# A change to a kernel

A Trainium2 kernel in raw Bass. Each change is traced through the code before it is run; then its result is given, and at the end why.

## The inputs

From the reference program:

~~~python
D_MODEL = 1024
BATCH = 1
SEQ = 256
DEPTH = 2
DEC_BATCH = 8
DEC_SEQ = 1
PAST_LEN = 1024
PAGE_SIZE = 128
BRANCH_W = D_MODEL // 2
HEAD_DIM = 64
ROPE_THETA = 500000.0
EPS = 1e-6
NEG = -1e30
FORCE = 1e9
Q_BLOCK = 128
HG_HEADS = 4
HG_K = BRANCH_W // HG_HEADS
HG_V = BRANCH_W // HG_HEADS
HG_CHUNK = 64
DSA_HEADS = BRANCH_W // HEAD_DIM
DSA_KV_HEADS = 2
IDX_HEADS = 8
IDX_DIM = 64
DSA_TOPK = 256
NSA_HEADS = BRANCH_W // HEAD_DIM
NSA_KV_HEADS = 2
CMP_BLOCK = 32
CMP_STRIDE = 16
CMP_HIDDEN = HEAD_DIM
SEL_BLOCK = 64
SEL_TOPN = 16
WINDOW = 512
DSA_KV_W = DSA_KV_HEADS * HEAD_DIM
NSA_KV_W = NSA_KV_HEADS * HEAD_DIM
IN_SPLITS = (
    HG_HEADS * HG_K, HG_HEADS * HG_K, HG_HEADS * HG_V, BRANCH_W,
    DSA_HEADS * HEAD_DIM, DSA_KV_W, DSA_KV_W, IDX_HEADS * IDX_DIM, IDX_DIM, IDX_HEADS, BRANCH_W,
    NSA_HEADS * HEAD_DIM, NSA_KV_W, NSA_KV_W, NSA_KV_W, NSA_KV_W, NSA_KV_W, NSA_KV_W, NSA_HEADS * 3, BRANCH_W,
    D_MODEL, D_MODEL, D_MODEL,
)
def setup_inputs(seed: int = 0) -> dict:
    key = jax.random.key(seed)
    ks = jax.random.split(key, 20)
    nrm = lambda k, shape, scale: scale * jax.random.normal(k, shape, jnp.float32)
    n_pages = PAST_LEN // PAGE_SIZE
    n_used = DEC_BATCH * n_pages
    n_phys = n_used + (n_used + 3) // 4
    page_table = jax.random.permutation(ks[2], n_phys)[:n_used].reshape(DEC_BATCH, n_pages).astype(jnp.int32)
    wc = min(WINDOW, PAST_LEN)
    return {
        'x_prompt': nrm(ks[0], (BATCH, SEQ, D_MODEL), 1.0),
        'x_sample': nrm(ks[1], (DEC_BATCH, DEC_SEQ, D_MODEL), 1.0),
        'cache_kv': nrm(ks[3], (DEPTH, n_phys, PAGE_SIZE, CACHE_W), 1.0),
        'page_table': page_table,
        'state_win': nrm(ks[4], (DEPTH, DEC_BATCH, wc, WIN_W), 1.0),
        'state_hgrn': nrm(ks[5], (DEPTH, DEC_BATCH, HG_HEADS, HG_K, HG_V), 0.3),
        'norm_g': 1.0 + nrm(ks[6], (DEPTH, D_MODEL), 0.02),
        'w_in': nrm(ks[7], (DEPTH, D_MODEL, IN_COLS), D_MODEL ** -0.5),
        'hgrn_lb_logits': nrm(ks[8], (DEPTH, HG_HEADS * HG_K), 0.5),
        'hgrn_onorm_g': 1.0 + nrm(ks[9], (DEPTH, HG_HEADS * HG_V), 0.02),
        'dsa_qk_norm_g': 1.0 + nrm(ks[10], (DEPTH, 2, HEAD_DIM), 0.02),
        'dsa_idx_k_norm_g': 1.0 + nrm(ks[11], (DEPTH, IDX_DIM), 0.02),
        'nsa_qk_norm_g': 1.0 + nrm(ks[12], (DEPTH, 4, HEAD_DIM), 0.02),
        'nsa_cmp_pe': nrm(ks[13], (DEPTH, 2, CMP_BLOCK, HEAD_DIM), 0.1),
        'nsa_cmp_w1': nrm(ks[14], (DEPTH, 2, CMP_BLOCK * HEAD_DIM, CMP_HIDDEN), (CMP_BLOCK * HEAD_DIM) ** -0.5),
        'nsa_cmp_b1': nrm(ks[15], (DEPTH, 2, CMP_HIDDEN), 0.01),
        'nsa_cmp_w2': nrm(ks[16], (DEPTH, 2, CMP_HIDDEN, HEAD_DIM), CMP_HIDDEN ** -0.5),
        'w_branch': nrm(ks[17], (DEPTH, 3, BRANCH_W, D_MODEL), BRANCH_W ** -0.5),
        'w_out': nrm(ks[18], (DEPTH, D_MODEL, D_MODEL), D_MODEL ** -0.5),
    }
def setup_inputs(seed=0):
    import zlib
    import numpy as np
    out = dict(_drawn_inputs(seed))
    spreads = {}
    factors = {'hgrn_onorm_g': 5.776,
     'dsa_qk_norm_g': 7.088,
     'dsa_idx_k_norm_g': 6.094,
     'nsa_qk_norm_g': 4.405,
     'nsa_cmp_pe': 5.228,
     'nsa_cmp_b1': 43.758}
    for name, (base, spread) in spreads.items():
        noise = np.random.default_rng([zlib.crc32(name.encode()), seed]).standard_normal(out[name].shape)
        drawn = base * np.exp(spread * noise) if base else spread * noise
        out[name] = jnp.asarray(drawn.astype(out[name].dtype))
    for name, factor in factors.items():
        out[name] = (out[name] * factor).astype(out[name].dtype)
    return out
~~~

## The kernel

This version passes the check below. Parts that the changes do not touch are left out, as marked.

~~~python
import numpy as np
import concourse.bass as bass
from concourse import mybir
from contextlib import ExitStack
F32 = mybir.dt.float32
I32 = mybir.dt.int32
ALU = mybir.AluOpType
ACT = mybir.ActivationFunctionType
AXX = mybir.AxisListType.X
D = 1024
LP = 256
NS = 8
LT = LP + NS
# ... lines 14 to 18 left out
HD = 64
NH = 8
KD = D // 128
TOPK_P, TOPK_S = 64, 256
CB, CS = 32, 16
# ... lines 24 to 44 left out
def _pair(name, col, z, g, kind="T"):
    segs = [(col + 128 * g, 128), (col + 256 + 128 * g, 128)]
    return (name, segs, [(kind, z + 2 * g, 0, 128), (kind, z + 2 * g + 1, 128, 128)])
SLABS = [
# ... lines 49 to 71 left out
SQUARES = {GROUPS[n][0] + i: (b, i, n) for n, b in (("k", 0), ("dq", 1), ("nq", 0)) for i in range(GROUPS[n][1])}
# ... lines 73 to 82 stand in the diff
NSLOT = 3
# ... lines 84 to 89 left out
SLOT_AT, SLOT_USES, SLOT_DMAS = {}, [0] * NSLOT, [0] * NSLOT
for _i, _n in enumerate(STREAM):
# ... lines 92 to 94 left out
    SLOT_AT[_n] = (_s, SLOT_USES[_s], SLOT_DMAS[_s])
JOB_AT, LAST_JOB, NJOB = {}, {}, 0
for _n in FRONT + BACK + GATES:
    if _n in SLAB_OF:
        for _j, _job in enumerate(SLAB_OF[_n][2]):
            JOB_AT[_n, _j] = NJOB
            NJOB += 2 if _job[0] == "V" else 1
# ... lines 102 to 108 stand in the diff
_off = 0
for _name, _w in (("ident", 128), ("head_ones", 128), ("ones", 128), ("rot", 128), ("cos", LT), ("sin", LT),
# ... lines 111 to 169 left out
def hybrid_step(nc, x_prompt, x_sample, cache_kv, page_table, state_win, state_hgrn, norm_g, w_in,
# ... lines 171 to 174 left out
    with ctx:
        def sb(name, shape, dt=F32):
            return ctx.enter_context(nc.sbuf_tensor(name, shape, dt))
        def sem(name):
            return ctx.enter_context(nc.semaphore(name))
# ... lines 180 to 182 left out
        hT = sb("hT", [128, KD, LT])
# ... lines 184 to 190 left out
        work = sb("work", [NS, PAST + 8])
        top8 = sb("top8", [128, 8])
        kn = sb("kn", [128, 3, NS])
        vn = sb("vn", [NS, 3, 128])
# ... lines 195 to 204 stand in the diff
        lbl = sb("lbl", [128, DEPTH + 1, 4])
        lb = sb("lb", [128, 4])
        lb1 = sb("lb1", [128, 4])
        pt = sb("pt", [1, NS * NPG], I32)
# ... lines 209 to 216 stand in the diff
            assert off + n <= ARENA, (off, shape)
            v = arena[0:rows, off:off + n]
            if len(shape) == 2:
                v = v.rearrange("p (a b) -> p a b", a=shape[0])
            if len(shape) == 3:
                v = v.rearrange("p (a b c) -> p a b c", a=shape[0], b=shape[1])
            if len(shape) == 4:
                v = v.rearrange("p (a b c d) -> p a b c d", a=shape[0], b=shape[1], c=shape[2])
            return v
        Z = at(0, NZ, LT)
        row = at(7392, 3, CW)
# ... lines 228 to 247 left out
        S = at(14112, NS, 4, 128)
# ... lines 249 to 286 left out
        SS = at(20480, PAST + 8)
# ... lines 288 to 296 stand in the diff
        rstd = at(23500, LT)
# ... lines 298 to 300 left out
        ident, head_ones, ones, rot = K("ident"), K("head_ones"), K("ones"), K("rot")
        lvl = K("levels").rearrange("p (l t) -> p l t", l=8).bitcast(I32)
        causal = K("causal")
        ps = ctx.enter_context(nc.psum_tensor("ps", [128, 8, 512], F32))
        all_steps = []
        class Steps:
            def __init__(self, name, steps, lead=0):
                self.sem, self.steps, self.done, self.lead = sem(name), list(steps), 0, lead
                self.n = len(self.steps)
                all_steps.append(self)
            def __call__(self, r, step):
                return r * self.n + (self.steps.index(step) + 1 + self.lead * self.n)
            def before(self, r, step):
                assert self.lead
                return r * self.n + (self.steps.index(step) + 1)
            def mark(self, step):
                assert self.steps[self.done % len(self.steps)] == step, (step, self.steps, self.done)
                self.done += 1
                return 1
        consts_in, x_in, pages_in, small_in = sem("consts_in"), sem("x_in"), sem("pages_in"), sem("small_in")
        w1_in = sem("w1_in")
        S_in, gsel_in, v_in = sem("S_in"), sem("gsel_in"), [sem(f"v_in{i}") for i in range(2)]
        slab_in = [sem(f"slab_in{i}") for i in range(NSLOT)]
# ... lines 324 to 336 left out
        norm_p = Steps("norm_p", ["small", "sum"])
# ... lines 338 to 355 left out
        hg_v = Steps("hg_v", ["f", "d 0", "a diag"] + sum([[f"d {i + 1}"] * (i < 8) + [f"m {i}"]
# ... lines 357 to 362 stand in the diff
                                                                 for a in range(3)], []))
        at_v = Steps("at_v", ["s 000", "s 001", "y0", "s 010", "s 011"] + [f"n 0{t}{g}" for t, g in GH]
                     + sum([sum([[f"s {a + 1}{t}{g}" for g in range(2)] * (a < 2) + [f"ev {a}{t}"] for t in range(2)], [])
                            + [f"n {a + 1}{t}{g}" for t, g in GH] * (a < 2) for a in range(3)], []))
        cp_p = Steps("cp_p", ["h 0", "h 1", "out 0", "out 1", "s", "t", "o"] + [f"gb {i}" for i in range(12)])
        cp_v = Steps("cp_v", ["sum 0", "sum 1", "s", "n", "nb", "ev"] + [f"gb {i}" for i in range(12)]
# ... lines 369 to 374 left out
        dc_p = Steps("dc_p", sum([[f"h {g}", f"w {g}"] for g in GR[:-1]], [])
                     + ["h 3", "new", "w 3", "s cmp", "t cmp", "imp", "group imp", "PT", "oT"])
        dc_v = Steps("dc_v", [f"sum {g}" for g in GR] + ["s cmp", "n cmp", "ptx cmp", "imp", "drop", "masked", "new p", "scaled", "ev"])
        dc_a = Steps("dc_a", sum([[f"hb {g}", f"hid {g}", f"c {g}"] for g in GR[:-1]], []) + ["scores", "hb 3", "hid 3", "c 3"]
# ... lines 379 to 387 stand in the diff
        sinb = lambda n: K("sin").unsqueeze(1).to_broadcast([128, n, LT])
        halves = (slice(0, HD), slice(HD, 128))
# ... lines 390 to 395 left out
        def slab_view(name):
            slot = SLOT_AT[name][0]
            k = 4 if name[0] == "b" else KD
            return slab[:, slot, :].rearrange("p (k c) -> p k c", k=k)
# ... lines 400 to 461 left out
        def _(sp):
# ... lines 463 to 465 left out
# ... lines 466 to 477 stand in the diff
            sp.wait_ge(init_done, 2)
            small_loads(0)
            for l in range(DEPTH):
                l1 = bass.ds(l, 1)
                def send(name):
                    slot = SLOT_AT[name][0]
                    at_ = STREAM.index(name)
                    if l and at_ < NSLOT:
                        sp.wait_ge(ga_p.sem, ga_p(l - 1, LAST_USE[LAST_IN_SLOT[slot]]))
                    if at_ >= NSLOT:
# ... lines 488 to 493 stand in the diff
                        sp.dma_start(dst, src).then_inc(slab_in[slot], 16)
                for name in FRONT:
                    if name in SLAB_OF:
                        send(name)
# ... lines 498 to 516 left out
                for h in range(4):
                    sp.dma_start(S[:, :, h, :], state_hgrn[l1, :, h].rearrange("a s k v -> k (a s) v")).then_inc(S_in, 16)
                for name in GATES[3:] + STREAM[len(SLABS):len(SLABS) + 3]:
                    send(name)
                for kv in range(2):
# ... lines 522 to 533 stand in the diff
# ... lines 534 to 536 left out
# ... lines 537 to 543 stand in the diff
# ... lines 544 to 552 left out
# ... lines 553 to 558 stand in the diff
            pool.wait_ge(pages_in, 16)
            pages = page_numbers(pool, 1)
            for l in range(DEPTH):
                l1 = bass.ds(l, 1)
# ... lines 563 to 569 left out
                for t in range(2):
                    pool.dma_start(one(p_rows[l1, 0, t * 128:t * 128 + 128, :]), row[:, t, :]).then_inc(rows_out, 16)
                    pool.dma_start(one(p_win[l1, 0, t * 128:t * 128 + 128, :]), wrow[:, t, :]).then_inc(rows_out, 16)
                pool.dma_start(one(s_rows[l1, :, 0, :]), row[0:NS, 2, :]).then_inc(rows_out, 16)
                pool.dma_start(one(s_win[l1, :, WIN - 1, :]), wrow[0:NS, 2, :]).then_inc(rows_out, 16)
                pool.dma_start(s_win[l1, :, 0:WIN - 1, :].rearrange("a s w c -> (a s) w c"),
                               state_win[l1, :, 1:WIN, :].rearrange("a s w c -> (a s) w c")).then_inc(win_out, 16)
                pool.wait_ge(hg_a.sem, hg_a(l, "sfin"))
                pool.dma_start(p_hgrn[l1, 0].rearrange("a h k v -> k (a h) v"), cb[:, :, 0:128]).then_inc(hg_out, 16)
                pool.wait_ge(hg_v.sem, hg_v(l, "sn 1"))
                pool.dma_start(s_hgrn[l1].rearrange("a s h k v -> k (a s) h v"), S[:, :, :, :]).then_inc(hs_out, 16)
                for u, h2 in enumerate(halves):
                    for kv, z in enumerate((Z_NCK, Z_NCV)):
                        for g, h in enumerate(halves):
                            nc.gpsimd.tensor_copy(XP[h2, kv, :, g * NPB:(g + 1) * NPB],
# ... lines 585 to 594 stand in the diff
# ... lines 595 to 605 left out
        def _(pe):
            mm = nc.tensor.matmul
            pe.wait_ge(first_in, 16)
# ... lines 609 to 619 stand in the diff
                if k == KD - 1:
                    last.then_inc(norm_p.sem, norm_p.mark("sum"))
            pe.wait_ge(x_in, 48)
            for k in range(KD):
# ... lines 624 to 626 left out
                nc.tensor.transpose(ps[:, k, LP:LT], xsr[:, c], ident[0:NS, 0:NS]).then_inc(nx_p.sem, nx_p.mark(f"xT {k}"))
# ... lines 628 to 632 left out
            for l in range(DEPTH):
                def project(name, only=None):
                    slot, use, dmas = SLOT_AT[name]
# ... lines 636 to 668 left out
                def group(step):
                    kind, name = step.split()
# ... lines 671 to 716 left out
                for h in range(NH):
                    if h >= 2:
                        pe.wait_ge(pidx_a.sem, pidx_a(l, f"relu {h - 2}"))
                    r, j, bank = halves[h // 4], h % 4, 4 + h % 2
# ... lines 721 to 753 left out
                for i in range(2):
# ... lines 755 to 760 stand in the diff
# ... lines 761 to 820 left out
                def outer(i):
                    for h in range(4):
                        last = mm(ps[:, (2, 3, 6, 7)[h], :], HK[eight[h], :], VD[eight[h], 4 * i:4 * i + 4, :], start=True, stop=True)
                    last.then_inc(hg_p.sem, hg_p.mark(f"kv {i}"))
                pe.wait_ge(hg_v.sem, hg_v(l, "vd"))
# ... lines 826 to 831 stand in the diff
# ... lines 832 to 834 left out
                def scores(a, t):
                    _, zq, zk = attn[a]
                    for j in range(4):
                        for g, r in enumerate(halves):
# ... lines 839 to 841 left out
                            else:
# ... lines 843 to 855 stand in the diff
                                    last = nc.tensor.transpose(ps[:, (g, 2 + 2 * g + kb)[t], j * 128:j * 128 + 128], x[:, j, kb * 128:kb * 128 + 128], ident)
                            last.then_inc(at_p.sem, at_p.mark(f"t {a}{t}{g}"))
                        pe.wait_ge(at_a.sem, at_a(l, f"pt {a}{t}1"))
                        if a < 2:
# ... lines 860 to 876 stand in the diff
                last.then_inc(cp_p.sem, cp_p.mark("out 0"))
                pe.wait_ge(cp_a.sem, cp_a(l, "hid 1"))
# ... lines 879 to 898 stand in the diff
                pe.wait_ge(cp_v.sem, cp_v(l, "nb"))
                for i in range(12):
# ... lines 901 to 906 stand in the diff
                    pe.wait_ge(pg_a.sem, pg_a(l, f"K {w}"))
                    first, end = s == 0, s == NS - 1
                    if j < 4:
                        for a, h in enumerate(halves):
# ... lines 911 to 918 left out
                def compress(g, part):
                    kv = part // 2
# ... lines 921 to 975 left out
# ... lines 976 to 986 stand in the diff
                mm(ps[halves[1], 3, 0:NSEL], PTc[0:NCS, :], K("cover", NCS), start=True, stop=True).then_inc(dc_p.sem, dc_p.mark("imp"))
# ... lines 988 to 990 left out
# ... lines 991 to 996 stand in the diff
                for i in range(4):
# ... lines 998 to 1003 stand in the diff
# ... lines 1004 to 1006 left out
                for b in range(NS):
# ... lines 1008 to 1012 left out
# ... lines 1013 to 1044 stand in the diff
                                last = mm(ps[:, d % 4, 0:LT], v[:, j, dd * 128:dd * 128 + 128], Y[:, a, j, :], start=(j == 0), stop=(j == 3))
                            last.then_inc(ga_p.sem, ga_p.mark(f"b {a} {d}"))
                pe.wait_ge(ga_v.sem, ga_v(l, "b 2 7"))
# ... lines 1048 to 1078 left out
        def _(act):
            A = nc.scalar.activation
# ... lines 1081 to 1086 left out
            for l in range(DEPTH):
# ... lines 1088 to 1090 left out
                act.wait_ge(norm_p.sem, norm_p(l, "sum"))
# ... lines 1092 to 1181 left out
                A(RI.rearrange("p (b c) -> p b c", b=2), ps[0:ROWS, 6:8, :], ACT.Relu).then_inc(sidx_a.sem, sidx_a.mark("relu"))
                evacuate("hi1")
# ... lines 1184 to 1189 stand in the diff
                for i in range(9):
                    act.wait_ge(hg_v.sem, hg_v(l, f"d {i}"))
                    A(DE[i % 2], DE[i % 2], ACT.Exp).then_inc(hg_a.sem, hg_a.mark(f"e {i}"))
# ... lines 1193 to 1214 left out
                act.wait_ge(hg_p.sem, hg_p(l, "odT"))
# ... lines 1216 to 1221 stand in the diff
                A(hsq[:, 2, :], ps[:, 1, 0:352], ACT.Ln, scale=1.0 / 128, bias=epsb[:, :]).then_inc(hg_a.sem, hg_a.mark("ln ss"))
                act.drain()
                A(HSQ, HSQ, ACT.Exp, scale=-0.5).then_inc(hg_a.sem, hg_a.mark("rs"))
                def exps(a):
                    for t, g in GH:
                        act.wait_ge(at_v.sem, at_v(l, f"s {a}{t}{g}"))
                        x = SX[t][:, g, :].rearrange("p (j s) -> p j s", j=4)
                        c = 8 * t + 4 * g
# ... lines 1230 to 1235 stand in the diff
                        act.wait_ge(at_p.sem, at_p(l, f"t {a}{t}{g}"))
                        if a:
                            act.wait_ge(at_p.sem, at_p(l, f"o {a - 1}{t}"))
                        elif t:
# ... lines 1240 to 1246 left out
                for kv in range(2):
                    act.wait_ge(cp_p.sem, cp_p(l, f"h {kv}"))
                    copy(hB[:, kv, :], ps[HD:128, kv, 0:2 * NPB + 2]).then_inc(cp_a.sem, cp_a.mark(f"hb {kv}"))
                silu_gates(slice(2, 3))
# ... lines 1251 to 1256 stand in the diff
                        last = copy(ckP[:, 0:NCP], ps[:, 4, 0:NCP])
# ... lines 1258 to 1268 stand in the diff
                def hidden(g):
                    act.wait_ge(dc_v.sem, dc_v(l, f"sum {g}"))
                    for kv in range(2):
                        last = A(hid[:, kv].rearrange("p g b n -> p (g b) n"), hsd[:, 4 * kv:4 * kv + 4, :], ACT.Silu, bias=hbias[0:HD, kv:kv + 1])
# ... lines 1273 to 1277 left out
                for w in range(NW):
                    s, j = w // NU, w % NU
                    act.wait_ge(pg_p.sem, pg_p(l, f"T {w}"))
# ... lines 1281 to 1286 stand in the diff
                        for u in range(2):
# ... lines 1288 to 1296 left out
                copy(SS[:, 0:PAST].rearrange("p (b c) -> p b c", b=2), ps[:, 0:2, :], SCALE)
# ... lines 1298 to 1326 stand in the diff
        @block.vector
        def _(ve):
            TT, TS, STT, TC = nc.vector.tensor_tensor, nc.vector.tensor_scalar, nc.vector.scalar_tensor_tensor, nc.vector.tensor_copy
# ... lines 1330 to 1338 left out
            for k in range(KD):
                ve.wait_ge(nx_p.sem, nx_p(0, f"xT {k}"))
# ... lines 1341 to 1350 stand in the diff
                ve.wait_ge(consts_in, 16)
# ... lines 1352 to 1362 left out
            for l in range(DEPTH):
                ve.wait_ge(norm_a.sem, norm_a(l, "rstd"))
                for k in range(KD):
                    STT(hT[:, k, :], xT[:, k, :], gx[:, k:k + 1], rstd, ALU.mult, ALU.mult).then_inc(norm_v.sem, norm_v.mark(f"hT {k}"))
# ... lines 1367 to 1595 left out
                ve.drain().then_inc(cp_v.sem, cp_v.mark("ev"))
# ... lines 1597 to 1711 left out
                ve.wait_ge(dx_p.sem, dx_p(l, f"x {NS - 1}"))
# ... lines 1713 to 1727 left out
# ... lines 1728 to 1740 stand in the diff
                for d in range(KD):
                    ve.wait_ge(ga_p.sem, ga_p(l, f"o {d}"))
# ... lines 1743 to 1745 left out
                if l == DEPTH - 1:
                    for t in range(2):
                        ve.wait_ge(y_p.sem, y_p(0, f"y {4 * t + 3}"))
                        TC(xr[:, 1, t * 512:t * 512 + 512], ps[:, 6 + t, :]).then_inc(y_v.sem, y_v.mark(f"y {t}"))
                    ve.wait_ge(y_p.sem, y_p(0, "ys"))
                    TC(xsr.rearrange("p (b c) -> p b c", b=2), ps[0:NS, 0:2, :]).then_inc(y_v.sem, y_v.mark("ys"))
# ... lines 1752 to 1780 left out
~~~

## The check

Each version is built for the chip and then run in the instruction-level simulator with its race detector on. The run must end, and the outputs must be finite and agree with the reference within bounds. A version can fail by a data race, a semaphore race, a deadlock, NaN or inf, wrong values, a read of memory that it has not written, or a refusal by the build. The simulator fills memory that was never written with NaN and refuses most reads of bytes that still belong to an earlier tile.

## Change 1, to the kernel above

~~~diff
--- before.py
+++ after.py
@@ -73,10 +73,9 @@
 BACK = ["hf0", "hf1", "hq0", "hq1", "hi0", "hi1"]
 GATES = ["g00", "g01", "g10", "g11", "g20", "g21"]
 GATE_JOBS = [(n, j) for n in GATES for j in range(2)]
-GATE_SLABS = []
-for _a in range(3):
-    GATE_SLABS += [(f"m{_a}{i}", "mix", _a, i) for i in range(4)]
-    GATE_SLABS += [(f"b{_a}{i}", "branch", _a, i) for i in range(2)]
+GATE_SLABS = [(f"m{_a}{i}", "mix", _a, i) for _a in range(3) for i in range(4)]
+GATE_SLABS += [(f"b{_a}{i}", "branch", _a, i) for _a in range(3) for i in range(2)]
+NMIX = 3 * KD
 OUT_SLABS = [(f"o{i}", "out", 0, i) for i in range(4)]
 SLAB_OF = {s[0]: s for s in SLABS}
 STREAM = ([n for n in FRONT + BACK + GATES if n in SLAB_OF] + [s[0] for s in GATE_SLABS] + [s[0] for s in OUT_SLABS])
@@ -102,7 +101,7 @@
         LAST_JOB[_n] = NJOB
 LAST_USE = {}
 for _n, _kind, _a, _i in GATE_SLABS + OUT_SLABS:
-    LAST_USE[_n] = {"mix": f"m {_a} {2 * _i + 1}", "branch": f"b {_a} {4 * _i + 3}",
+    LAST_USE[_n] = {"mix": f"m {8 * _a + 2 * _i + 1}", "branch": f"b {_a} {4 * _i + 3}",
                     "out": f"o {2 * _i + 1}"}[_kind]
 LAST_IN_SLOT = {SLOT_AT[_n][0]: _n for _n in STREAM}
 CONST = {}
@@ -195,10 +194,10 @@
         gbs = sb("gbs", [128, 12, NS])
         gx = sb("gx", [128, KD])
         gains = sb("gains", [128, 7])
-        gains_row = sb("gains_row", [8, HD])
-        norm_row = sb("norm_row", [KD, 128])
+        small_row = sb("small_row", [128, 128])
+        gains_row, norm_row = small_row[64:71, 0:HD], small_row[32:32 + KD, :]
+        pe_row = small_row[0:CB, :].rearrange("p (a d) -> p a d", a=2)
         gho = sb("gho", [128, 4])
-        pe_row = sb("pe_row", [CB, 2, HD])
         peT = sb("peT", [128, 2, CB])
         b1 = sb("b1", [128, 2])
         hbias = sb("hbias", [128, 2])
@@ -209,8 +208,8 @@
         st = sb("st", [128, 64])
         spare = sb("spare", [128, 1])
         epsb = sb("epsb", [128, 1])
-        sa = sb("sa", [128, 64])
-        ARENA = 30472
+        sa = sb("sa", [128, 48])
+        ARENA = 30680
         arena = sb("arena", [128, ARENA])
         def at(off, *shape, rows=128):
             n = int(np.prod(shape))
@@ -288,9 +287,14 @@
         SW = at(21512, WIN + 8)
         PTd = at(22032, 20, ROWS)
         PTx = (at(23312, 20, ROWS), at(24592, 20, ROWS))
-        sig = at(0, KD, LT)
-        mT = at(2112, KD, LT)
-        mtmp = at(5280, 2, LT)
+        mix_at = [at(5280 + LT * d, LT) for d in range(KD)] + [at(27584 + LT * d, LT) for d in range(KD)]
+        mix_at += [at(30408, LT)] + [at(29088 + LT * d, LT) for d in range(5)] + [at(9000 + LT * d, LT) for d in range(2)]
+        raw = (at(5280, KD * LT), at(27584, KD * LT), at(29088, 6 * LT))
+        sig = (at(0, KD * LT), at(KD * LT, KD * LT))
+        sig_at = [at(LT * n, LT) for n in range(2 * KD)] + mix_at[2 * KD:]
+        mT = at(6336, KD, LT)
+        mtmp = at(8448, 2, LT)
+        spill = nc.dram_tensor("spill", [2, 128, KD * LT], F32, kind="Internal").ap()
         xr = at(24000, 2, D)
         xsr = at(26048, D)[0:NS]
         SQX = at(18208, KD, LT)
@@ -357,6 +361,9 @@
                      + [f"a {i - 1}"] * (1 <= i <= 7) for i in LV], []) + ["fq", "vd", "dqk", "sn 0", "sn 1"])
         hg_p = Steps("hg_p", ["a diag"] + [f"a {i}" for i in range(8)] + ["o", "kfT", "kd", "sfin", "qk", "od", "kv 0", "odT", "kv 1", "ss"])
         GH = [(t, g) for t in range(2) for g in range(2)]
+        mx_p = Steps("mx_p", [f"m {n}" for n in range(NMIX)])
+        mx_a = Steps("mx_a", [f"m {n}" for n in range(NMIX)])
+        spill_out, back_in = [sem(f"spill_out{a}") for a in range(2)], [sem(f"back_in{a}") for a in range(2)]
         at_p = Steps("at_p", ["s 00", "s 01"] + sum([sum([[f"t {a}{t}{g}" for g in range(2)] + [f"s {a + 1}{t}"] * (a < 2) + [f"o {a}{t}"]
                                                          for t in range(2)], []) for a in range(3)], []))
         at_a = Steps("at_a", [f"e 0{t}{g}" for t, g in GH] + sum([[f"pt {a}{t}{g}" for t, g in GH] + [f"e {a + 1}{t}{g}" for t, g in GH] * (a < 2)
@@ -379,9 +386,8 @@
                      + ["e cmp", "t cmp", "e", "PT"])
         dx_v = Steps("dx_v", [f"x {b}" for b in range(NS)])
         dx_p = Steps("dx_p", [f"x {b}" for b in range(NS)])
-        ga_p = Steps("ga_p", sum([[f"m {a} {d}" for d in range(KD)]
-                                  + [f"b {a} {d}" for d in range(KD)] for a in range(3)], []) + [f"o {i}" for i in range(KD)])
-        ga_a = Steps("ga_a", [f"m {a} {d}" for a in range(3) for d in range(KD)])
+        ga_p = Steps("ga_p", [f"b {a} {d}" for a in range(3) for d in range(KD)] + [f"o {i}" for i in range(KD)])
+        ga_a = Steps("ga_a", [f"sg {a}" for a in range(3)])
         ga_v = Steps("ga_v", [f"b {a} {d}" for a in range(3) for d in range(KD)])
         block = ctx.enter_context(nc.Block())
         cosb = lambda n: K("cos").unsqueeze(1).to_broadcast([128, n, LT])
@@ -466,12 +472,12 @@
             sp.dma_start(xsr, x_sample.rearrange("s o d -> s (o d)")).then_inc(x_in, 16)
             def small_loads(l):
                 l1 = bass.ds(l, 1)
-                sp.dma_start(norm_row[:, :], norm_g[l1, :].rearrange("a (k p) -> (a k) p", k=KD)).then_inc(small_in, 16)
+                sp.dma_start(norm_row, norm_g[l1, :].rearrange("a (k p) -> (a k) p", k=KD)).then_inc(small_in, 16)
                 sp.dma_start(gho[:, :], hgrn_onorm_g[l1, :].rearrange("a (h v) -> v (a h)", h=4)).then_inc(small_in, 16)
                 sp.dma_start(gains_row[0:2, :], dsa_qk_norm_g[l1].rearrange("a g d -> (a g) d")).then_inc(small_in, 16)
                 sp.dma_start(gains_row[2:3, :], dsa_idx_k_norm_g[l1]).then_inc(small_in, 16)
                 sp.dma_start(gains_row[3:7, :], nsa_qk_norm_g[l1].rearrange("a g d -> (a g) d")).then_inc(small_in, 16)
-                sp.dma_start(pe_row[:, :, :], nsa_cmp_pe[l1].rearrange("a k s d -> s (a k) d")).then_inc(small_in, 16)
+                sp.dma_start(pe_row, nsa_cmp_pe[l1].rearrange("a k s d -> s (a k) d")).then_inc(small_in, 16)
                 sp.dma_start(b1[0:HD, :], nsa_cmp_b1[l1].rearrange("a k d -> d (a k)")).then_inc(small_in, 16)
                 for i, (kv, c) in enumerate(((0, 0), (0, HD), (1, 0))):
                     sp.dma_start(w2[:, i, c:c + HD], nsa_cmp_w2[l, kv]).then_inc(small_in, 16)
@@ -488,6 +494,8 @@
                         old = STREAM[at_ - NSLOT]
                         if old in SLAB_OF:
                             sp.wait_ge(proj_ready, l * NJOB + LAST_JOB[old])
+                        elif old[0] == "m":
+                            sp.wait_ge(mx_p.sem, mx_p(l, LAST_USE[old]))
                         else:
                             sp.wait_ge(ga_p.sem, ga_p(l, LAST_USE[old]))
                     for dst, src in slab_sources(name, l):
@@ -522,12 +530,18 @@
                     for k in range(2):
                         sp.dma_start(w1[:, kv, :, k * HD:k * HD + HD],
                                      nsa_cmp_w1[l, kv].rearrange("(k t q) c -> k q t c", k=2, t=ST)[k]).then_inc(w1_in, 16)
+                for name in ("m03", "m10"):
+                    send(name)
                 sp.wait_ge(hg_out, l * 16 + 16)
                 sp.wait_ge(hs_out, l * 16 + 16)
                 sp.dma_start(gsel[0:24], gate_rows.rearrange("r (n c) -> r n c", n=12)).then_inc(gsel_in, 16)
+                for name in ("m11", "m12", "m13", "m20", "m21", "m22"):
+                    send(name)
                 sp.wait_ge(cp_v.sem, cp_v(l, "prompt done"))
                 for s in range(NS):
                     load_keys(sp, l, s, 0, pages)
+                    if s == 2:
+                        sp.wait_ge(spill_out[0], l * 16 + 16)
                     sw = state_win[l1, bass.ds(s, 1), :, :].rearrange("a b (t p) c -> p (a b t) c", t=4)
                     if s >= 2:
                         sp.wait_ge(pg_p.sem, pg_p(l, f"T {(s - 2) * NU + 4}"))
@@ -537,7 +551,13 @@
                 sp.wait_ge(dc_p.sem, dc_p(l, "h 3"))
                 for s in range(4, NS):
                     load_values(sp, l, s, 0, pages)
-                for name in STREAM[len(SLABS) + 3:]:
+                for name in ("m23", "b00", "b01"):
+                    send(name)
+                for a in range(2):
+                    sp.wait_ge(spill_out[a], l * 16 + 16)
+                    sp.wait_ge(dx_p.sem, dx_p(l, f"x {a + 1}"))
+                    sp.dma_start(sig[a], spill[a]).then_inc(back_in[a], 16)
+                for name in STREAM[STREAM.index("b10"):]:
                     send(name)
                 if l + 1 < DEPTH:
                     small_loads(l + 1)
@@ -553,6 +573,7 @@
         def _(pool):
             nc.gpsimd.memset(w2[:, :, :], 0.0)
             nc.gpsimd.memset(QF[:, :, :], 0.0)
+            nc.gpsimd.memset(small_row[:, :], 0.0)
             nc.gpsimd.memset(QC[:, :, :], 0.0)
             nc.gpsimd.memset(HVs, 0.0)
             pool.drain().then_inc(init_done, 1)
@@ -585,10 +606,17 @@
                                                   Z[h, z, 0:LP].rearrange("p (n t u) -> p t n u", t=ST, u=2)[:, :, :, u])
                         nc.gpsimd.tensor_copy(XP[h2, kv, :, 2 * NPB:], peT[h2, kv, :].rearrange("p (k t u) -> p t k u", t=ST, u=2)[:, :, :, u])
                 pool.drain().then_inc(windows, 1)
+                for a in range(2):
+                    pool.wait_ge(mx_a.sem, mx_a(l, f"m {8 * a + 7}"))
+                    if l:
+                        pool.wait_ge(back_in[a], l * 16)
+                    pool.dma_start(spill[a], raw[a]).then_inc(spill_out[a], 16)
                 pool.wait_ge(cp_v.sem, cp_v(l, "prompt done"))
                 pool.wait_ge(rows_out, l * 96 + 96)
                 for s in range(NS):
                     load_keys(pool, l, s, 1, pages)
+                    if s == 2:
+                        pool.wait_ge(spill_out[0], l * 16 + 16)
                     if s < 4:
                         load_values(pool, l, s, 1, pages)
                         window_values(pool, l, s)
@@ -609,11 +637,7 @@
             pe.wait_ge(init_done, 2)
             def small_transposes(l):
                 pe.wait_ge(small_in, l * 160 + 160)
-                nc.tensor.transpose(ps[0:HD, 7, 0:7], gains_row[0:7, :], ident[0:7, 0:7])
-                nc.tensor.transpose(ps[:, 7, 128:128 + KD], norm_row[:, :], ident[0:KD, 0:KD])
-                for kv in range(2):
-                    last = nc.tensor.transpose(ps[0:HD, 7, 8 + CB * kv:8 + CB * (kv + 1)], pe_row[:, kv, :], ident[0:CB, 0:CB])
-                last.then_inc(norm_p.sem, norm_p.mark("small"))
+                nc.tensor.transpose(ps[:, 7, 0:71], small_row[0:71, :], ident[0:71, 0:71]).then_inc(norm_p.sem, norm_p.mark("small"))
             def sum_squares(l, k):
                 pe.wait_ge(norm_a.sem, norm_a(l, f"sq {k}"))
                 last = mm(ps[:, 6, 0:LT], ones, SQX[:, k, :], start=(k == 0), stop=(k == KD - 1))
@@ -755,6 +779,22 @@
                     last = mm(ps[0:NS, 2 + i, :], iwS, RI[:, i * 512:i * 512 + 512], start=True, stop=True)
                 last.then_inc(sidx_p.sem, sidx_p.mark("flat"))
                 gates = iter(GATE_JOBS)
+                mixes = iter(range(NMIX))
+                def arrived(name):
+                    slot, use, dmas = SLOT_AT[name]
+                    pe.wait_ge(slab_in[slot], (l * SLOT_DMAS[slot] + dmas) * 16)
+                    return slab_view(name)
+                def mix(bank, after=None):
+                    n = next(mixes)
+                    if after is not None:
+                        pe.wait_ge(mx_a.sem, mx_a(l, f"m {after}"))
+                    a, d = n // KD, n % KD
+                    v = arrived(f"m{a}{d // 2}")
+                    for k in range(KD):
+                        last = mm(ps[:, bank, 0:LT], v[:, k, (d % 2) * 128:(d % 2) * 128 + 128], hT[:, k, :], start=(k == 0), stop=(k == KD - 1))
+                    last.then_inc(mx_p.sem, mx_p.mark(f"m {n}"))
+                def mixed(n):
+                    pe.wait_ge(mx_a.sem, mx_a(l, f"m {n}"))
                 Zq = Z[:, Z_HQ:Z_HQ + 4, :]
                 pe.wait_ge(hg_v.sem, hg_v(l, "f"))
                 pe.wait_ge(sidx_a.sem, sidx_a(l, "flat"))
@@ -826,6 +866,7 @@
                 outer(0)
                 pe.wait_ge(hg_a.sem, hg_a(l, "od"))
                 nc.tensor.transpose(ps[:, 4, all4], od[all4], ident[all4, all4]).then_inc(hg_p.sem, hg_p.mark("odT"))
+                mix(0)
                 pe.wait_ge(hg_v.sem, hg_v(l, "sn 0"))
                 outer(1)
                 pe.wait_ge(hg_a.sem, hg_a(l, "sq"))
@@ -843,13 +884,19 @@
                                 last = mm(ps[:, 2 + 2 * g + j // 2, (j % 2) * 256:(j % 2) * 256 + 256], q, Z[r, zk, 0:256], start=True, stop=True)
                     last.then_inc(at_p.sem, at_p.mark(f"s {a}{t}"))
                 pe.wait_ge(hg_a.sem, hg_a(l, "ln ss"))
+                mixed(0)
                 scores(0, 0)
                 pe.wait_ge(hg_v.sem, hg_v(l, "sn 1"))
                 scores(0, 1)
+                mix(6)
+                mix(7)
+                mix(6, after=1)
                 for a in range(3):
                     for t in range(2):
                         for g in range(2):
                             pe.wait_ge(at_v.sem, at_v(l, f"n {a}{t}{g}"))
+                            if a and t == 0:
+                                mixed(3 + 2 * a)
                             x = SX[t][:, g, :].rearrange("p (j s) -> p j s", j=4)
                             for kb in range(t + 1):
                                 for j in range(4):
@@ -860,17 +907,25 @@
                             scores(a + 1, t)
                         if a:
                             pe.wait_ge(at_v.sem, at_v(l, f"ev {a - 1}{t}"))
+                        else:
+                            mixed(3)
                         for kb in range(t + 1):
                             for g, r in enumerate(halves):
                                 last = mm(ps[r, 6 + t, :], values(a, kb)[:, r], PT[t][:, g, kb * 512:kb * 512 + 512], start=(kb == 0), stop=(kb == t))
                         last.then_inc(at_p.sem, at_p.mark(f"o {a}{t}"))
-                pe.wait_ge(at_v.sem, at_v(l, "ev 21"))
+                    if a < 2:
+                        pe.wait_ge(at_v.sem, at_v(l, f"ev {a}0"))
+                        mix(6)
+                        pe.wait_ge(at_v.sem, at_v(l, f"s {a + 1}01"))
+                        mix(0)
                 pe.wait_ge(windows, l + 1)
                 pe.wait_ge(w1_in, l * 64 + 64)
                 for kv in range(2):
                     for t in range(ST):
                         last = mm(ps[:, kv, 0:2 * NPB + 2], w1[:, kv, t, :], XP[:, kv, t, :], start=(t == 0), stop=(t == ST - 1))
                     last.then_inc(cp_p.sem, cp_p.mark(f"h {kv}"))
+                mix(2)
+                pe.wait_ge(at_v.sem, at_v(l, "ev 21"))
                 pe.wait_ge(cp_a.sem, cp_a(l, "hid 0"))
                 for g in range(2):
                     last = mm(ps[:, 4, 0:NCP], w2[:, g, :], hidP[:, 0, g * NPB:g * NPB + NCP], start=(g == 0), stop=(g == 1))
@@ -879,20 +934,28 @@
                 for g in range(2):
                     last = mm(ps[0:NCP, 5, g * HD:(g + 1) * HD], hidP[:, 1, g * NPB:g * NPB + NCP], w2[:, 2, 0:HD], start=True, stop=True)
                 last.then_inc(cp_p.sem, cp_p.mark("out 1"))
+                mix(3)
                 pe.wait_ge(cp_a.sem, cp_a(l, "out 1"))
                 for t in range(2):
                     for h in range(NH):
                         r, j = halves[h // 4], h % 4
                         last = mm(ps[:, 4 + 2 * (h // 4) + t, j * NCP:j * NCP + NCP], Z[r, Z_NQ + j, t * 128:t * 128 + 128], ckP[r, 0:NCP], start=True, stop=True)
                 last.then_inc(cp_p.sem, cp_p.mark("s"))
+                mix(2, after=8)
+                mix(3, after=9)
+                mix(2, after=10)
+                mixed(12)
                 pe.wait_ge(cp_v.sem, cp_v(l, "n"))
                 for t in range(2):
                     for h in range(NH):
                         last = nc.tensor.transpose(ps[0:NCP, h // 2, (h % 2) * 256 + t * 128:(h % 2) * 256 + t * 128 + 128], SC[:, t, h, :], ident)
                 last.then_inc(cp_p.sem, cp_p.mark("t"))
+                mix(7)
                 pe.wait_ge(cp_a.sem, cp_a(l, "t"))
                 for g in range(2):
                     for t in range(2):
+                        if g and t:
+                            mixed(13)
                         last = mm(ps[:, 4 + 2 * g + t, :], cvP[0:NCP, :], PTC[0:NCP, 4 * g:4 * g + 4, t * 128:t * 128 + 128], start=True, stop=True)
                 last.then_inc(cp_p.sem, cp_p.mark("o"))
                 pe.wait_ge(gsel_in, l * 16 + 16)
@@ -901,6 +964,10 @@
                     if i >= 4:
                         pe.wait_ge(cp_v.sem, cp_v(l, f"gb {i - 4}"))
                     mm(ps[:, i % 4, 0:LT], gsel[0:24, i, :], nbs[0:24, :], start=True, stop=True).then_inc(cp_p.sem, cp_p.mark(f"gb {i}"))
+                    if i in (3, 6, 9):
+                        pe.wait_ge(cp_v.sem, cp_v(l, "ev"))
+                        mix(4 + i // 3)
+                mixed(16)
                 pe.wait_ge(cp_v.sem, cp_v(l, "prompt done"))
                 def page_scores(w):
                     s, j = w // NU, w % NU
@@ -976,11 +1043,13 @@
                 for i in range(2):
                     last = mm(ps[0:ROWS, i, :], ex, work[:, i * 512:i * 512 + 512], start=True, stop=True)
                 last.then_inc(dc_p.sem, dc_p.mark("new"))
+                mix(6)
                 compressed(3)
                 pe.wait_ge(dc_a.sem, dc_a(l, "c 3"))
                 for b in range(NS):
                     last = mm(ps[0:ROWS, 3, 0:NCS], QC[:, 1, b * ROWS:(b + 1) * ROWS], ckd[:, b, :], start=(b == 0), stop=(b == NS - 1))
                 last.then_inc(dc_p.sem, dc_p.mark("s cmp"))
+                mix(6, after=17)
                 pe.wait_ge(dc_v.sem, dc_v(l, "n cmp"))
                 nc.tensor.transpose(ps[0:NCS, 4, 0:ROWS], sc4[0:ROWS, 0:NCS], ident[0:ROWS, 0:ROWS]).then_inc(dc_p.sem, dc_p.mark("t cmp"))
                 pe.wait_ge(dc_a.sem, dc_a(l, "t cmp"))
@@ -991,6 +1060,9 @@
                 pe.wait_ge(dc_v.sem, dc_v(l, "imp"))
                 mm(ps[halves[1], 3, 0:NSEL], K("group_sum")[halves[1], :], dr[halves[1], 0:NSEL], start=True, stop=True)\
                     .then_inc(dc_p.sem, dc_p.mark("group imp"))
+                mix(6, after=18)
+                mix(5)
+                mixed(19)
                 pe.wait_ge(dc_v.sem, dc_v(l, "new p"))
                 for i in range(8):
                     nc.tensor.transpose(ps[:, 2 + 4 * (i // 4), (i % 4) * 128:(i % 4) * 128 + 128], SS[:, i * 128:i * 128 + 128], ident)
@@ -998,6 +1070,7 @@
                     nc.tensor.transpose(ps[:, 4, i * ROWS:(i + 1) * ROWS], SW[0:ROWS, i * 128:i * 128 + 128], ident[0:ROWS, 0:ROWS])
                 nc.tensor.transpose(ps[0:NS, 4, 256:384], dr[:, 24:24 + NS], ident)
                 nc.tensor.transpose(ps[0:NS, 4, 384:448], dr[0:ROWS, 32:32 + NS], ident[0:ROWS, 0:ROWS]).then_inc(dc_p.sem, dc_p.mark("PT"))
+                mix(3)
                 pe.wait_ge(dc_a.sem, dc_a(l, "PT"))
                 outs = [ps[halves[0], 0, 0:128], ps[halves[1], 0, 0:128], ps[halves[0], 1, 0:128]]
                 for a in range(3):
@@ -1013,32 +1086,22 @@
                     for i in range(4):
                         last = mm(outs[2], PTx[b % 2][:, 2 * NPG + i, :], Vw[:, b, i, :], start=False, stop=end and i == 3)
                     last.then_inc(dx_p.sem, dx_p.mark(f"x {b}"))
+                mix(3, after=21)
                 pe.wait_ge(dc_v.sem, dc_v(l, "scaled"))
                 nc.tensor.transpose(ps[:, 6, 0:128], so[:, 0, :], ident)
                 for a in range(2):
                     last = nc.tensor.transpose(ps[:, 6, 128 + a * ROWS:128 + (a + 1) * ROWS], so[0:ROWS, 1 + a, :], ident[0:ROWS, 0:ROWS])
                 last.then_inc(dc_p.sem, dc_p.mark("oT"))
-                def arrived(name):
-                    slot, use, dmas = SLOT_AT[name]
-                    pe.wait_ge(slab_in[slot], (l * SLOT_DMAS[slot] + dmas) * 16)
-                    return slab_view(name)
+                mix(5)
                 for a in range(3):
-                    for i in range(4):
-                        v = arrived(f"m{a}{i}")
-                        for jj in range(2):
-                            d = 2 * i + jj
-                            bank = 4 + d % 2
-                            if a or d >= 2:
-                                pe.wait_ge(ga_a.sem, ga_a(l, f"m {a} {d - 2}" if d >= 2 else f"m {a - 1} {d + 6}"))
-                            for k in range(KD):
-                                last = mm(ps[:, bank, 0:LT], v[:, k, jj * 128:jj * 128 + 128], hT[:, k, :], start=(k == 0), stop=(k == KD - 1))
-                            last.then_inc(ga_p.sem, ga_p.mark(f"m {a} {d}"))
-                    if a == 0:
+                    if a == 1:
                         pe.wait_ge(dc_v.sem, dc_v(l, "ev"))
                     for i in range(2):
                         v = arrived(f"b{a}{i}")
                         for dd in range(4):
                             d = 4 * i + dd
+                            if a == 0 and d == 3:
+                                mixed(22)
                             if a or d >= 4:
                                 pe.wait_ge(ga_v.sem, ga_v(l, f"b {a} {d - 4}" if d >= 4 else f"b {a - 1} {d + 4}"))
                             for j in range(4):
@@ -1184,6 +1247,11 @@
                 act.wait_ge(sidx_p.sem, sidx_p(l, "flat"))
                 copy(work[:, 0:PAST].rearrange("p (b c) -> p b c", b=2), ps[0:NS, 2:4, :]).then_inc(sidx_a.sem, sidx_a.mark("flat"))
                 gates = iter(GATE_JOBS)
+                mixes = iter(range(NMIX))
+                def take(bank, func=ACT.Copy):
+                    n = next(mixes)
+                    act.wait_ge(mx_p.sem, mx_p(l, f"m {n}"))
+                    A(mix_at[n], ps[:, bank, 0:LT], func).then_inc(mx_a.sem, mx_a.mark(f"m {n}"))
                 act.wait_ge(hg_v.sem, hg_v(l, "f"))
                 A(D_, fT[:, :, 0:LP], ACT.Ln).then_inc(hg_a.sem, hg_a.mark("ln"))
                 DE = (E_, D_)
@@ -1216,6 +1284,7 @@
                 copy(HO[:, :, seq_cols], ps[:, 4, 0:128].rearrange("p (h s) -> p h s", h=4)[:, :, 0:NS]).then_inc(hg_a.sem, hg_a.mark("odT"))
                 act.drain()
                 A(HSQ, HO.rearrange("p h t -> p (h t)"), ACT.Square).then_inc(hg_a.sem, hg_a.mark("sq"))
+                take(0)
                 act.wait_ge(hg_p.sem, hg_p(l, "ss"))
                 hsq = HSQ.rearrange("p (i c) -> p i c", i=3)
                 A(hsq[:, 0:2, :], ps[:, 4:6, 0:352], ACT.Ln, scale=1.0 / 128, bias=epsb[:, :])
@@ -1230,6 +1299,10 @@
                         for j in range(4):
                             A(x[:, j, :], x[:, j, :], ACT.Exp, bias=st[:, c + j:c + j + 1], accum_out=sa[:, c + j:c + j + 1])
                         act.drain().then_inc(at_a.sem, at_a.mark(f"e {a}{t}{g}"))
+                        if a == 0 and (t, g) != (0, 0):
+                            take((6, 7, 6)[2 * t + g - 1])
+                        if a and t:
+                            take((6, 0)[g])
                 exps(0)
                 for a in range(3):
                     for t, g in GH:
@@ -1251,6 +1324,7 @@
                 for kv in range(2):
                     act.wait_ge(cp_v.sem, cp_v(l, f"sum {kv}"))
                     A(hidP[:, kv, :], hS[:, kv, 0:2 * NPB], ACT.Silu, bias=hbias[0:HD, kv:kv + 1]).then_inc(cp_a.sem, cp_a.mark(f"hid {kv}"))
+                take(2)
                 for kv in range(2):
                     act.wait_ge(cp_p.sem, cp_p(l, f"out {kv}"))
                     if kv == 0:
@@ -1258,11 +1332,17 @@
                     else:
                         last = copy(cvP[0:NCP, :], ps[0:NCP, 5, 0:128])
                     last.then_inc(cp_a.sem, cp_a.mark(f"out {kv}"))
+                take(3)
+                take(2)
                 act.wait_ge(cp_v.sem, cp_v(l, "s"))
                 A(SC, SC, ACT.Exp).then_inc(cp_a.sem, cp_a.mark("e"))
+                take(3)
+                take(2)
                 act.wait_ge(cp_p.sem, cp_p(l, "t"))
                 copy(PTC[0:NCP].rearrange("p h t -> p (h t)").rearrange("p (b c) -> p b c", b=4), ps[0:NCP, 0:4, :]).then_inc(cp_a.sem, cp_a.mark("t"))
                 A(nbs[0:24, :], Z[32:56, Z_IW, :], ACT.Exp, scale=-1.0).then_inc(cp_a.sem, cp_a.mark("nb"))
+                for bank in (7, 5, 6, 7):
+                    take(bank)
                 def shift(g):
                     act.wait_ge(dc_p.sem, dc_p(l, f"h {g}"))
                     copy(hbd, ps[HD:128, 7, :].rearrange("p (x n) -> p x n", x=8)[:, :, 1:]).then_inc(dc_a.sem, dc_a.mark(f"hb {g}"))
@@ -1281,6 +1361,8 @@
                     if w >= 2:
                         act.wait_ge(pg_p.sem, pg_p(l, f"s {w - 2}"))
                     copy(KT[:, w % 2, :], ps[:, 3 + 2 * (w % 2), :]).then_inc(pg_a.sem, pg_a.mark(f"K {w}"))
+                    if w == 0:
+                        act.wait_ge(spill_out[1], l * 16 + 16)
                     if j < 4:
                         if s % 2 == 0 and s >= 4 and j == 0:
                             act.wait_ge(dc_p.sem, dc_p(l, f"h {s // 2 - 2}"))
@@ -1298,29 +1380,38 @@
                 copy(SW[0:ROWS, 0:WIN], ps[0:ROWS, 2, :], SCALE)
                 act.drain().then_inc(dc_a.sem, dc_a.mark("scores"))
                 shift(3)
+                take(6)
                 hidden(3)
                 take_compressed(3)
                 act.wait_ge(dc_v.sem, dc_v(l, "s cmp"))
                 A(sc4[0:ROWS, 0:NCS], sc4[0:ROWS, 0:NCS], ACT.Exp, bias=st[0:ROWS, 40:41], accum_out=sa[0:ROWS, 40:41])
                 act.drain().then_inc(dc_a.sem, dc_a.mark("e cmp"))
+                take(6)
                 act.wait_ge(dc_p.sem, dc_p(l, "t cmp"))
                 copy(PTc[0:NCS, :], ps[0:NCS, 4, 0:ROWS]).then_inc(dc_a.sem, dc_a.mark("t cmp"))
+                take(6)
                 act.wait_ge(dc_v.sem, dc_v(l, "masked"))
                 A(SW[0:ROWS, 0:WIN + 1], SW[0:ROWS, 0:WIN + 1], ACT.Exp, bias=st[0:ROWS, 44:45], accum_out=sa[0:ROWS, 44:45])
                 A(SS[:, 0:PAST + 1], SS[:, 0:PAST + 1], ACT.Exp, bias=st[:, 43:44], accum_out=sa[:, 43:44])
                 act.drain().then_inc(dc_a.sem, dc_a.mark("e"))
+                take(5)
                 act.wait_ge(dc_p.sem, dc_p(l, "PT"))
                 for i in range(2):
                     copy(PTd[:, 8 * i:8 * i + 8, :].rearrange("p i r -> p (i r)"), ps[:, 2 + 4 * i, :])
                 copy(PTd[:, 16:20, :].rearrange("p i r -> p (i r)"), ps[:, 4, 0:256])
                 copy(pn8, ps[0:NS, 4, 256:448])
                 act.drain().then_inc(dc_a.sem, dc_a.mark("PT"))
+                take(3)
+                act.drain()
                 for a in range(3):
-                    for d in range(KD):
-                        act.wait_ge(ga_p.sem, ga_p(l, f"m {a} {d}"))
-                        if a:
-                            act.wait_ge(ga_v.sem, ga_v(l, f"b {a - 1} {d}"))
-                        A(sig[:, d, :], ps[:, 4 + d % 2, 0:LT], ACT.Sigmoid).then_inc(ga_a.sem, ga_a.mark(f"m {a} {d}"))
+                    if a < 2:
+                        act.wait_ge(back_in[a], l * 16 + 16)
+                        x = sig[a]
+                    else:
+                        x = raw[2]
+                    A(x, x, ACT.Sigmoid).then_inc(ga_a.sem, ga_a.mark(f"sg {a}"))
+                take(3, ACT.Sigmoid)
+                take(5, ACT.Sigmoid)
             for t in range(2):
                 act.wait_ge(y_p.sem, y_p(0, f"y {4 * t + 3}"))
                 copy(xr[:, 0, t * 512:t * 512 + 512], ps[:, 4 + t, :]).then_inc(y_a.sem, y_a.mark(f"y {t}"))
@@ -1341,10 +1432,11 @@
                 TC(xT[:, k, :], ps[:, k, 0:LT]).then_inc(nx_v.sem, nx_v.mark(f"x {k}"))
             def small(l):
                 ve.wait_ge(norm_p.sem, norm_p(l, "small"))
-                TC(gx[:, :], ps[:, 7, 128:128 + KD])
+                TC(gx[:, :], ps[:, 7, 32:32 + KD])
                 for h in halves:
-                    TC(gains[h, :], ps[0:HD, 7, 0:7])
-                    TC(peT[h, :, :].rearrange("p a s -> p (a s)"), ps[0:HD, 7, 8:8 + 2 * CB])
+                    TC(gains[h, :], ps[0:HD, 7, 64:71])
+                    for a, r in enumerate(halves):
+                        TC(peT[h, a, :], ps[r, 7, 0:CB])
                 ve.drain().then_inc(norm_v.sem, norm_v.mark("small"))
             def lower_bounds():
                 ve.wait_ge(lb_in, 32)
@@ -1728,13 +1820,16 @@
                 TT(Y[:, 2, :, seq_cols], Y[:, 2, :, seq_cols], o3[:, 3], ALU.mult)
                 ve.drain().then_inc(dc_v.sem, dc_v.mark("ev"))
                 for a in range(3):
+                    ve.wait_ge(ga_a.sem, ga_a(l, f"sg {a}"))
                     for d in range(KD):
-                        ve.wait_ge(ga_a.sem, ga_a(l, f"m {a} {d}"))
+                        if a == 2 and d >= 6:
+                            ve.wait_ge(mx_a.sem, mx_a(l, f"m {16 + d}"))
                         ve.wait_ge(ga_p.sem, ga_p(l, f"b {a} {d}"))
+                        gate = sig_at[8 * a + d]
                         if a == 0:
-                            TT(mT[:, d, :], ps[:, d % 4, 0:LT], sig[:, d, :], ALU.mult)
+                            TT(mT[:, d, :], ps[:, d % 4, 0:LT], gate, ALU.mult)
                         else:
-                            TT(mtmp[:, d % 2, :], ps[:, d % 4, 0:LT], sig[:, d, :], ALU.mult)
+                            TT(mtmp[:, d % 2, :], ps[:, d % 4, 0:LT], gate, ALU.mult)
                             ve.drain()
                             TT(mT[:, d, :], mT[:, d, :], mtmp[:, d % 2, :], ALU.add)
                         ve.drain().then_inc(ga_v.sem, ga_v.mark(f"b {a} {d}"))
~~~

### Trace

1. Hunks in order.
- GATE_SLABS: all "m" slabs first, then "b"; `NMIX` = 24; LAST_USE "m" names change.
- `small_row` [128,128] replaces three row buffers; `sa` 64→48; ARENA 30472→30680.
- `mix_at`, `raw`, `sig`, `sig_at`, `mT`, `mtmp` placed; DRAM `spill`.
- New Steps mx_p and mx_a; sems spill_out and back_in; shorter ga_p, ga_a.
- SP: send waits on mx_p; sends split; waits on spill_out; loads back into `sig[a]`.
- Pool: memset of small_row; spill DMAs; wait at s == 2.
- PE: one small transpose; `mix`/`mixed` spread over banks 0, 2, 3, 5, 6, 7; "ev 21" and "ev" waits moved.
- ACT: `take` calls; wait on spill_out[1]; bulk sigmoids.
- DVE: new PSUM columns in `small`; gates from `sig_at`.

2. Space. Removed per partition: gains_row 256 B, norm_row 512 B, pe_row 512 B, sa 64 B = 1344 B. Added: small_row 512 B, arena 208·4 = 832 B = 1344 B. The total is unchanged. The highest new arena end is 30408+264 = 30672 ≤ 30680. Printed `sa` indices reach 44 (exps use 8t+4g+j ≤ 15); the uses in left-out lines cannot be seen.

3. Small transpose. pe is rows 0–31, norm 32–39, gains 64–70; the output is `ps[:, 7, 0:71]`. gx reads columns 32–39, gains columns 64–70 of partitions 0–63. pe row column a·64+d lands on partition a·64+d, which `peT[h, a, :] <- ps[r, 7, 0:CB]` reads. Are rows 40–63 or gains columns 64–127 NaN? No: `memset(small_row[:, :], 0.0)` precedes the Pool drain into init_done, and SP waits for init_done 2 before loading.

4. Do the mix and take sequences agree?
PE: n0 bank 0; n1–3 banks 6, 7, 6; n4–7 banks 6, 0, 6, 0; n8–12 banks 2, 3, 2, 3, 2; n13 bank 7; gb i = 3, 6, 9 give 5, 6, 7 (n14–16); n17–19 bank 6; n20 bank 5; n21, n22 bank 3; n23 bank 5.
ACT: 0; `(6,7,6)`; `(6,0)` twice; 2, 3, 2, 3, 2; 7, 5, 6, 7; 6, 6, 6; 5; 3; 3, 5. All 24 match in order and bank, so the Steps asserts hold.

5. Slabs. n uses m{n//8}{(n%8)//2}; last use is 8a+2i+1. With three slots, m03 waits for m00's "m 1" and m10 for "m 3", both before the attention loop. m11, m12, m13, m20, m21, m22 wait for m 5, 7, 9, 11, 13, 15. n14 needs m13, sent after m 9; n16 needs m20, sent after m 11. gsel is sent before these, so gb is not starved. m23 waits for "m 17", b00 "m 19", b01 "m 21"; n21 uses m22, sent much earlier. n22 needs m23, which waits for nothing later than n17 except the value loads before it, and those feed the x loop that precedes n22. b10 waits for "m 23", which PE reaches before branch 0. No cycle there.

6. Attention banks. n1 and n2 follow "sn 1", which frees 6 and 7; n3 waits for take 1. `mixed(3)` precedes o 00. After a = 0, "ev 00" frees bank 6 for n4 and "s 101" frees bank 0 for n5. In a = 1, `mixed(5)` precedes the transposes into bank 0, and covers n4 before o 10. a = 2 repeats it with 7.
Can ACT block? take 4 stands between e 110 and e 111. PE issues n4 after "ev 00", which stands before "n 1.." in at_v, so no dependence returns to e 111.
n0 in bank 0 precedes scores(0, 0) through `mixed(0)`. The earlier user of bank 0 in the recurrent part is in left-out lines.

7. Compression. n8 in bank 2 follows the loop's wait on pt 211, which evacuates banks 2–5. "ev 21" now stands after h 0/1 (banks 0, 1) and before s (banks 4–7), which still protects 6 and 7. n10, n11, n12 carry after=8, 9, 10, and `mixed(12)` precedes the transposes into 0–3. n13 in bank 7 follows cp_v "n"; `mixed(13)` stands before the only o write to bank 7. n14–16 follow cp_v "ev". This closes.

8. Decode. Could compressed(3) overwrite n17 if it used bank 6? take 17 precedes hidden(3) on ACT, and "hid 3" must precede the compressed result, so the order holds. n18, n19 wait on 17, 18; `mixed(19)` precedes PT into bank 6. ACT's take 19 stands before the wait for "masked"; PE issues n19 after group imp, which needs nothing later from ACT than "t cmp", already issued by ACT. `mixed(22)` protects bank 3 at b 0 3, and n23's bank 5 follows take 20.

9. Destinations. n0–7 fill 5280–7392 = raw[0]; n8–15 fill 27584–29696 = raw[1]; n16 is 30408–30672, n17–21 are 29088–30408, together raw[2]. n17–19 overlap raw[1]. ACT waits for `spill_out[1]` at w == 0, long before take 17, so the DMA's read is finished. Pool spills after mx_a "m 7" and "m 15", both attached to ACT's instructions. For s ≥ 2, `spill_out[0]` guards the value loads on both queues. Whether Z rows 20–27 are dead when take 0 writes them depends on the left-out row map; nothing printed shows a live one.

10. Return. SP waits for spill_out[a] and dx_p x 1 or x 2 before writing sig[0] (0–2112) and sig[1] (2112–4224); the value-buffer addresses are left out. The Trainium skill (DMA page) says only the full completion increment shows that data landed: ACT waits `back_in[a]` at l·16+16. In layer 1, Pool waits back_in at 16 before rewriting spill, so neither sem has two increments in flight. ACT drains before the in-place sigmoid of raw[2].
mT (6336–8448) and mtmp (8448–8976) do not touch sig or 9000–9528. n22 and n23 get Sigmoid in take, and DVE waits "m 22"/"m 23" for d ≥ 6; gates 16–21 are covered by "sg 2". DVE's order of a, d agrees with sig_at.

11. Branch 0 no longer waits for dc_v "ev". Does it read an unfinished Y? ev's printed write is to Y[:, 2], while branch 0 reads Y[:, 0]; the at_v step "y0" is far earlier, and PE has since waited on later at_v and cp_v steps. Banks 0, 1 are free after "scaled", waited before oT; bank 2 was copied before dc_a "PT". a == 1 waits for "ev". ACT's removed ga_v waits guarded the reuse of the single sig buffer; each a now has its own.

12. Weighing. No printed line gives a fault. The riskiest access is n17 over the not yet spilled raw[1], closed by `act.wait_ge(spill_out[1], l * 16 + 16)`. What remains is the liveness of reused arena ranges and bank 0 at n0 in left-out lines; a fault there would be a data race or wrong values. The forecast is a pass.

Verdict before the run: it passes the check (chance of passing: 75 in 100).

### Result

The version passed the check. It also gave the right result on a Trainium2 chip.

## Why change 1 passed

A near version failed with a data race:

~~~text
PsumBankConflict: PSUM bank conflict (core 0): PE WRITE(ps) and the earlier PE WRITE(ps) both use PSUM bank 7, partitions 0-31, and nothing orders them: the earlier instruction is PE instruction #25 and engine PE is only synchronized with PE instructions through #24. PSUM collision: two Tensor Engine matmuls from different row tiles (stationary operands at SBUF partitions 64 and 32, tiling mode 32x128) write the same PSUM bank quadrant (partitions 0-63 and 0-127) without ordering. The PE array runs different row tiles of one tiling mode concurrently; on trn2 this is NRT error 1004 (PSUM_COLLISION) at 4 or more fp32 columns per matmul and silently wrong sums at 1-2 columns.
[cut]
~~~

From that version to this one:

~~~diff
--- before.py
+++ after.py
@@ -574,4 +574,5 @@
             nc.gpsimd.memset(w2[:, :, :], 0.0)
             nc.gpsimd.memset(QF[:, :, :], 0.0)
+            nc.gpsimd.memset(small_row[:, :], 0.0)
             nc.gpsimd.memset(QC[:, :, :], 0.0)
             nc.gpsimd.memset(HVs, 0.0)
@@ -637,9 +638,5 @@
             def small_transposes(l):
                 pe.wait_ge(small_in, l * 160 + 160)
-                nc.tensor.transpose(ps[0:HD, 7, 0:7], gains_row, ident[64:71, 64:71])
-                nc.tensor.transpose(ps[:, 7, 128:128 + KD], norm_row, ident[32:32 + KD, 32:32 + KD])
-                for kv in range(2):
-                    last = nc.tensor.transpose(ps[0:HD, 7, 8 + CB * kv:8 + CB * (kv + 1)], pe_row[:, kv, :], ident[0:CB, 0:CB])
-                last.then_inc(norm_p.sem, norm_p.mark("small"))
+                nc.tensor.transpose(ps[:, 7, 0:71], small_row[0:71, :], ident[0:71, 0:71]).then_inc(norm_p.sem, norm_p.mark("small"))
             def sum_squares(l, k):
                 pe.wait_ge(norm_a.sem, norm_a(l, f"sq {k}"))
@@ -1104,4 +1101,6 @@
                         for dd in range(4):
                             d = 4 * i + dd
+                            if a == 0 and d == 3:
+                                mixed(22)
                             if a or d >= 4:
                                 pe.wait_ge(ga_v.sem, ga_v(l, f"b {a} {d - 4}" if d >= 4 else f"b {a - 1} {d + 4}"))
@@ -1434,8 +1433,9 @@
             def small(l):
                 ve.wait_ge(norm_p.sem, norm_p(l, "small"))
-                TC(gx[:, :], ps[:, 7, 128:128 + KD])
+                TC(gx[:, :], ps[:, 7, 32:32 + KD])
                 for h in halves:
-                    TC(gains[h, :], ps[0:HD, 7, 0:7])
-                    TC(peT[h, :, :].rearrange("p a s -> p (a s)"), ps[0:HD, 7, 8:8 + 2 * CB])
+                    TC(gains[h, :], ps[0:HD, 7, 64:71])
+                    for a, r in enumerate(halves):
+                        TC(peT[h, a, :], ps[r, 7, 0:CB])
                 ve.drain().then_inc(norm_v.sem, norm_v.mark("small"))
             def lower_bounds():
~~~

The easiest place to break was the new packing of the small parameters. In the kernel before the change, `gains_row`, `norm_row` and `pe_row` were separate tensors, each starting at partition 0, so their transposes into bank 7 shared a row tile. In `small_row` they lie at partitions 64, 32 and 0.

The near version kept separate transposes. Its message names stationary operands at partitions 64 and 32 writing bank 7, partitions 0-63 and 0-127. Those match `ps[0:HD, 7, 0:7]` from `gains_row` and `ps[:, 7, 128:128 + KD]` from `norm_row`; no wait stood between them.

The rule is in the message and in the Trainium skill (PSUM page): different row tiles of one tiling mode may not write one PSUM bank quadrant at the same time, and TensorE queue order does not prevent it.

This version issues one `nc.tensor.transpose(ps[:, 7, 0:71], small_row[0:71, :], ident[0:71, 0:71])`, so no second row-tile transpose is left to collide. DVE's reads move with it: gx to columns 32-39, gains to 64-70, `peT` to 0-31 of both halves. The wider read takes in rows 40-63 and gains columns 64-127, which no load fills; `nc.gpsimd.memset(small_row[:, :], 0.0)` fills them before `init_done` lets the loads start. Leaving that memset out was not run.

The diff holds one more change: `mixed(22)` before b 0 3. Without it no printed wait orders that write to bank 3 after ACT's read of n22. The part of the message shown does not report this, and it plays no part in the bank 7 fault.

The trace in hindsight. Step 3 decided the small transpose: layout, new columns and memset all check. It never asked about row tiles, though the near version broke exactly there, so that risk was passed over rather than closed. Steps 2, 4, 5 and 9 recount correctly: 1344 bytes each way, 24 matching banks, slab waits up to "m 23", `raw[2]` ending at 30672.

Steps 6, 9 and 10 left doubts in lines not printed: the earlier user of bank 0, whether Z rows 20-27 are dead, and the value-buffer addresses. The simulator pass shows none is a fault on the schedule it checked; the chip's right result is one more run. Step 12 named n17 over `raw[1]`; its spill wait holds.

To carry over. When small tensors that each started at partition 0 are packed into one buffer at different partition offsets, check whether their TensorE instructions now sit in different row tiles and write one PSUM bank. If they are merged into one instruction, check that every byte of the wider read has been written.
